# A change to a kernel

A Trainium2 kernel in Tile. Each change is traced through the code before it is run; then its result is given, and at the end why.

## The inputs

From the reference program:

~~~python
D_MODEL = 2048
BATCH = 1
SEQ = 256
DEPTH = 2
N_A_LAYERS = DEPTH // 2
N_B_LAYERS = DEPTH - N_A_LAYERS
GM_WIDTH = 2 * D_MODEL
GM_GROUPS = 16
GM_GROUP_DIM = GM_WIDTH // GM_GROUPS
CHUNK = 128
N_HEADS = 16
QK_NOPE_DIM = 128
QK_ROPE_DIM = 64
V_HEAD_DIM = 128
Q_LORA_RANK = 512
KV_LORA_RANK = 512
ATTN_WIDTH = N_HEADS * V_HEAD_DIM
ROPE_THETA = 10000.0
Q_BLOCK = 128
EPS = 1e-6
kernel_name = "yoco_gmlp_mla_adaln_trunk"
_drawn_inputs = setup_inputs
def setup_inputs(seed: int = 0) -> dict:
    key = jax.random.key(seed)
    ks = iter(jax.random.split(key, 32))
    D = D_MODEL
    def nrm(shape, std):
        return std * jax.random.normal(next(ks), shape, jnp.float32)
    return {
        "x": nrm((BATCH, SEQ, D), 1.0),
        "c": nrm((BATCH, D), 1.0),
        "ada_w": nrm((DEPTH, D, 3 * D), 0.5 * D ** -0.5),
        "ada_b": nrm((DEPTH, 3 * D), 0.02),
        "norm_g": 1.0 + nrm((DEPTH, D), 0.02),
        "a_w_in": nrm((N_A_LAYERS, D, 3 * GM_WIDTH), D ** -0.5),
        "a_ln_g": 1.0 + nrm((N_A_LAYERS, GM_WIDTH), 0.02),
        "a_ln_b": nrm((N_A_LAYERS, GM_WIDTH), 0.02),
        "a_w_s": nrm((N_A_LAYERS, GM_GROUPS, CHUNK, CHUNK), CHUNK ** -0.5),
        "a_b_s": 1.0 + nrm((N_A_LAYERS, GM_GROUPS, CHUNK), 0.1),
        "a_w_out": nrm((N_A_LAYERS, GM_WIDTH, D), GM_WIDTH ** -0.5),
        "kv_ada_w": nrm((D, 2 * D), 0.5 * D ** -0.5),
        "kv_ada_b": nrm((2 * D,), 0.02),
        "kv_norm_g": 1.0 + nrm((D,), 0.02),
        "kv_w_dkv": nrm((D, KV_LORA_RANK + QK_ROPE_DIM), D ** -0.5),
        "kv_g_kva": 1.0 + nrm((KV_LORA_RANK,), 0.02),
        "kv_w_ukv": nrm((KV_LORA_RANK, N_HEADS * (QK_NOPE_DIM + V_HEAD_DIM)), KV_LORA_RANK ** -0.5),
        "kv_g_kn": 1.0 + nrm((QK_NOPE_DIM,), 0.02),
        "kv_g_kr": 1.0 + nrm((QK_ROPE_DIM,), 0.02),
        "b_w_in": nrm((N_B_LAYERS, D, Q_LORA_RANK + ATTN_WIDTH), D ** -0.5),
        "b_g_qa": 1.0 + nrm((N_B_LAYERS, Q_LORA_RANK), 0.02),
        "b_w_uq": nrm((N_B_LAYERS, Q_LORA_RANK, N_HEADS * (QK_NOPE_DIM + QK_ROPE_DIM)), Q_LORA_RANK ** -0.5),
        "b_g_qn": 1.0 + nrm((N_B_LAYERS, QK_NOPE_DIM), 0.02),
        "b_g_qr": 1.0 + nrm((N_B_LAYERS, QK_ROPE_DIM), 0.02),
        "b_w_out": nrm((N_B_LAYERS, ATTN_WIDTH, D), ATTN_WIDTH ** -0.5),
    }
def setup_inputs(seed=0):
    import zlib
    import numpy as np
    out = dict(_drawn_inputs(seed))
    spreads = {}
    factors = {'ada_b': 3.776,
     'norm_g': 8.0,
     'a_ln_g': 8.0,
     'a_ln_b': 8.0,
     'a_b_s': 3.811,
     'kv_ada_b': 8.0,
     'kv_norm_g': 8.0,
     'kv_g_kva': 22.108,
     'kv_g_kn': 24.571,
     'kv_g_kr': 31.771,
     'b_g_qa': 8.0,
     'b_g_qn': 26.149,
     'b_g_qr': 34.051}
    for name, (base, spread) in spreads.items():
        noise = np.random.default_rng([zlib.crc32(name.encode()), seed]).standard_normal(out[name].shape)
        drawn = base * np.exp(spread * noise) if base else spread * noise
        out[name] = __import__('jax').numpy.asarray(drawn.astype(out[name].dtype))
    for name, factor in factors.items():
        out[name] = (out[name] * factor).astype(out[name].dtype)
    return out
~~~

## The kernel

This version passes the check below.

~~~python
from collections import deque
from contextlib import ExitStack, nullcontext
import concourse.bass as bass
import concourse.tile as tile
from concourse import mybir
from concourse._compat import with_exitstack
from concourse.masks import make_identity
F32 = mybir.dt.float32
F32R = mybir.dt.float32r
AF = mybir.ActivationFunctionType
ALU = mybir.AluOpType
AX = mybir.AxisListType
PSUM = bass.MemoryType.PSUM
P = 128
D = 2048
S = 256
NT = S // P
GW = 2 * D
GROUPS = 16
DN = 128
DR = 64
DV = 128
R = 512
EPS = 1e-6
KD = D // P
NB = 1024
NEG = -3.0e38
VEC_COLS = ["norm_g0", "norm_g1", "kv_norm_g", "kva", "qa", "gqn", "gkn", "bs", "bsh0", "bsc0", "bga0", "bsh1", "bsc1", "bga1", "bshk", "bsck"]
VEC_W = [KD, KD, KD, R // P, R // P, 1, 1, GROUPS] + 8 * [KD]
DQ = DN + DR
SCALE = float(DQ) ** -0.5
STAGES = (1, 1, 2, 2, 2)
TAIL = 1
AQ = 0.8
BQ = 0.75
EARLY = 4
MM = 4
BANKS = ({"mb": 2, "aux": 2}, {"mb": 1, "aux": 3}, {"tr": 1, "aux": 3})
SCRATCH = {"a": 4, "b": 4, "pair": 4, "h": 2, "sq": 2, "rm": 2}
LEAD = 1
RAW = 4
FIRST = 1
STOP = 13
START = 3
CQ = 0.3
BQ2 = 0.75
CUT = 4
FQ = 0.5
QLEAD = 1
OQ = 0.7
class Banks:
    def __init__(self, tc):
        self.tc, self.phase, self.ctx = tc, -1, ExitStack()
        self.mm = self.ctx.enter_context(tc.tile_pool(name="psm", bufs=MM, space=PSUM))
        self.sub = ExitStack()
        self.next()
    def next(self):
        self.sub.close()
        self.phase += 1
        self.n = -1
        self.split = BANKS[self.phase]
        self.pool = self.sub.enter_context(self.tc.tile_pool(name=f"ps{self.phase}", bufs=1, space=PSUM))
    def close(self):
        self.sub.close()
        self.ctx.close()
    def tile(self, tag, name):
        if tag == "mm":
            self.n += 1
            if self.n % (MM + self.split.get("mb", 0)) < MM:
                return self.mm.tile([P, 512], F32, tag=tag, name=name)
            tag = "mb"
        tag = tag if tag in self.split else "aux"
        return self.pool.tile([P, 512], F32, tag=tag, name=name, bufs=self.split[tag])
@with_exitstack
def trunk_kernel(ctx: ExitStack, tc: tile.TileContext, a: dict, out: bass.AP):
    nc = tc.nc
    ctx.enter_context(tc.manual_schedule(engines={nc.sync.engine}))
    const = ctx.enter_context(tc.tile_pool(name="const", bufs=1))
    big = ctx.enter_context(tc.tile_pool(name="big", bufs=13))
    wraw = ctx.enter_context(tc.tile_pool(name="wraw", bufs=RAW))
    wsp = ctx.enter_context(tc.tile_pool(name="wsp", bufs=4))
    tmp = ctx.enter_context(tc.tile_pool(name="tmp", bufs=2))
    sml = ctx.enter_context(tc.tile_pool(name="sml", bufs=4))
    banks = Banks(tc)
    ctx.callback(banks.close)
    def slot(name, dtype=F32):
        return big.tile([P, 2048], dtype, tag="big", name=name)
    def scratch(shape, name, tag="a", dtype=F32):
        return tmp.tile(shape, dtype, tag=tag, name=name, bufs=SCRATCH[tag])
    def bank(name, tag="aux"):
        return banks.tile(tag, name)
    crow = slot("crow")
    nc.sync.dma_start(crow[0:1, :], a["c"])
    xt = []
    for t in range(NT):
        x_sb = slot(f"x{t}")
        nc.sync.dma_start(x_sb, a["x"][t * P:(t + 1) * P, :])
        xt.append(x_sb)
    vec = const.tile([P, sum(VEC_W)], F32, name="vec")
    nc.sync.dma_start(vec, a["vecs"])
    col, o = {}, 0
    for n, w in zip(VEC_COLS, VEC_W):
        col[n] = vec[:, o:o + w]
        o += w
    s_b = slot("s_b")
    nc.scalar.activation(crow[0:1, :], crow[0:1, :], AF.Silu)
    nc.gpsimd.partition_broadcast(s_b, crow[0:1, :])
    ident = const.tile([P, P], F32, name="ident")
    make_identity(nc, ident)
    nhalf = const.tile([P, 4], F32, name="nhalf")
    nc.vector.memset(nhalf, -0.5)
    def rstd_of(ms, n, scale=1.0):
        t = sml.tile([P, 4], F32, tag="rs0", name="rs0")
        r = sml.tile([P, 4], F32, tag="rs1", name="rs1")
        nc.vector.tensor_scalar(out=t[:, :n], in0=ms, scalar1=scale, scalar2=EPS, op0=ALU.mult, op1=ALU.add)
        nc.gpsimd.tensor_tensor(out=r[:, :n], in0=t[:, :n], in1=nhalf[:, :n], op=ALU.pow)
        return r[:, :n]
    def squares(dst, src, tag="sq", scale=1.0):
        j = scratch([P, src.shape[-1]], "sq", tag)
        nc.scalar.activation(j, src, AF.Square, scale=scale, accum_out=dst)
    def rms_rstd(pieces):
        n = len(pieces)
        ss = sml.tile([P, 4], F32, tag="ss4", name="ss4")
        for i, p in enumerate(pieces):
            squares(ss[:, i:i + 1], p, "a")
        return rstd_sum(ss, n, sum(p.shape[-1] for p in pieces))
    def rstd_sum(ss, n, width):
        if n > 1:
            sq = sml.tile([P, 1], F32, tag="ss1", name="ss1")
            nc.vector.tensor_reduce(out=sq, in_=ss[:, :n], axis=AX.X, op=ALU.add)
        else:
            sq = ss[:, 0:1]
        return rstd_of(sq, 1, 1.0 / width)
    def split(src, hi, lo):
        nc.scalar.copy(hi, src)
        nc.vector.tensor_tensor(out=lo, in0=src, in1=hi.bitcast(F32), op=ALU.subtract)
    hold = [None]
    class Ada:
        def __init__(self, name, w, c0):
            self.w, self.c0, self.k, self.name = w, c0, 0, name
            self.col = const.tile([P, KD], F32, name="col_" + name)
        def step(self):
            k, n = self.k, self.name
            r0 = self.c0 + k * P
            t = wraw.tile([P, D], F32, tag="raw", name="araw")
            nc.sync.dma_start(t, self.w[r0:r0 + P, :])
            o = self.col[:, k:k + 1]
            parts = CUT if n == "ga1" else 1
            acc, w = col["b" + n][:, k:k + 1], D // parts
            for i in range(parts):
                c = slice(i * w, (i + 1) * w)
                dst = o if i == parts - 1 else sml.tile([P, 1], F32, tag="part", name="part")
                with tc.issue_after(hold[0].ins) if hold[0] else nullcontext():
                    nc.vector.tensor_tensor_reduce(out=t[:, c], in0=t[:, c], in1=s_b[:, c], scale=1.0, scalar=acc, op0=ALU.mult, op1=ALU.add, accum_out=dst)
                acc = dst
            if n.startswith("sc"):
                g = col[{"sc0": "norm_g0", "sc1": "norm_g1", "sck": "kv_norm_g"}[n]][:, k:k + 1]
                nc.vector.scalar_tensor_tensor(out=o, in0=o, scalar=1.0, in1=g, op0=ALU.add, op1=ALU.mult)
            self.k += 1
    ada_w, kvw = a["ada_wT"], a["kv_ada_wT"]
    ada = {
        "sh0": Ada("sh0", ada_w[0], 0), "sc0": Ada("sc0", ada_w[0], D), "ga0": Ada("ga0", ada_w[0], 2 * D),
        "sh1": Ada("sh1", ada_w[1], 0), "sc1": Ada("sc1", ada_w[1], D), "ga1": Ada("ga1", ada_w[1], 2 * D),
        "shk": Ada("shk", kvw, 0), "sck": Ada("sck", kvw, D),
    }
    background = [n for k in range(KD) for n in ("ga0",)] + [n for k in range(KD) for n in ("sh1", "sc1")] + \
                 [n for k in range(KD) for n in ("shk", "sck")] + [n for k in range(KD) for n in ("ga1",)]
    quota = [0.0]
    def bg(amount):
        quota[0] += amount
        while quota[0] >= 1.0 and background:
            quota[0] -= 1.0
            ada[background.pop(0)].step()
    def bg_until(left):
        while len(background) > left:
            ada[background.pop(0)].step()
    class Gate:
        def __init__(self, n):
            self.ada, self.rows, self.done = ada[n], None, set()
        def piece(self, i):
            if self.rows is None:
                self.rows = slot("gate")
            g = self.rows[:, i * 512:(i + 1) * 512]
            if i not in self.done:
                self.done.add(i)
                while self.ada.k < 4 * i + 4:
                    ada[background.pop(0)].step()
                p = bank("px")
                for j in range(4):
                    nc.tensor.transpose(p[:, j * P:(j + 1) * P], self.ada.col[:, 4 * i + j:4 * i + j + 1].broadcast_to([P, P]), ident)
                nc.scalar.copy(g, p)
            return g
    class Norm:
        def __init__(self, xt, name):
            self.xt = xt
            self.ts = [slot(f"{name}T{i}") for i in range(2)]
            self.st = [sml.tile([P, 4], F32, tag="st4", name="st4") for _ in range(NT)]
            self.rb, self.name = None, name
        def sums(self, t, q):
            squares(self.st[t][:, q:q + 1], self.xt[t][:, q * 512:(q + 1) * 512], "a")
        def flip(self, t, q):
            p = bank("px")
            for j in range(4):
                nc.tensor.transpose(p[:, j * P:(j + 1) * P], self.xt[t][:, (q * 4 + j) * P:(q * 4 + j + 1) * P], ident)
            dst = self.ts[q // 2].rearrange("p (k t) -> p k t", t=S)[:, (q % 2) * 4:(q % 2) * 4 + 4, t * P:(t + 1) * P]
            nc.scalar.copy(dst, p.rearrange("p (k t) -> p k t", t=P))
        def rows(self, t):
            for q in range(4):
                self.sums(t, q)
            r = rstd_sum(self.st[t], 4, D)
            for q in range(4):
                x = self.xt[t][:, q * 512:(q + 1) * 512]
                nc.vector.tensor_scalar_mul(x, x, r)
                self.flip(t, q)
        def chunk(self, t, q):
            self.sums(t, q)
            self.flip(t, q)
        def finish(self, t):
            if self.rb is None:
                self.rb = const.tile([P, S], F32, name=self.name + "rb")
            r = rstd_sum(self.st[t], 4, D)
            p = bank("px")
            nc.tensor.transpose(p[:, :P], r.broadcast_to([P, P]), ident)
            nc.scalar.copy(self.rb[:, t * P:(t + 1) * P], p[:, :P])
        def scale(self, k0, k1, t0=0, t1=S):
            x = self.ts[k0 // 8].rearrange("p (k t) -> p k t", t=S)[:, k0 % 8:(k1 - 1) % 8 + 1, t0:t1]
            rb = self.rb[:, t0:t1].unsqueeze(1).broadcast_to([P, k1 - k0, t1 - t0])
            nc.vector.tensor_tensor(out=x, in0=x, in1=rb, op=ALU.mult)
        def h(self, n, k, hi, lo, t0=0, t1=S):
            src = self.ts[k // 8][:, (k % 8) * S + t0:(k % 8) * S + t1]
            h = scratch([P, S], "h", "h")[:, :t1 - t0]
            nc.scalar.activation(h, src, AF.Identity, scale=ada["sc" + n].col[:, k:k + 1], bias=ada["sh" + n].col[:, k:k + 1])
            nc.scalar.copy(hi, h)
            return nc.vector.tensor_tensor(out=lo, in0=h, in1=hi.bitcast(F32), op=ALU.subtract)
    def small_pair():
        return [scratch([P, 2, S], g, "pair", F32R) for g in ("shi", "slo")]
    class H:
        def __init__(self, name):
            self.s = [[slot(f"{name}{'hl'[w]}{i}", F32R) for i in range(2)] for w in range(2)]
        def at(self, w, k):
            return self.s[w][k // 8][:, (k % 8) * S:(k % 8 + 1) * S]
        def lhs(self, kk):
            return lambda c, w: self.at(w, 2 * kk + c)
    def load_split(w, kk, n, nk=2):
        raw = wraw.tile([P, nk, n], F32, tag="raw", name="raw")
        nc.sync.dma_start(raw, w[kk * nk * P:(kk + 1) * nk * P, :].rearrange("(c p) n -> p c n", p=P))
        per = max(1, NB // n) if n < NB else 1
        parts = []
        for c0 in range(0, nk, per):
            hi = wsp.tile([P, per, n], F32R, tag="hi", name="hi")
            lo = wsp.tile([P, per, n], F32R, tag="lo", name="lo")
            split(raw[:, c0:c0 + per, :], hi, lo)
            parts += [(hi[:, c, :], lo[:, c, :]) for c in range(per)]
        return parts
    def mms(ps, t, lh, wt, widths, first, last, apart=False):
        offs = [sum(widths[:i]) for i in range(len(widths))]
        for some in ([[i] for i in range(len(widths))] if apart else [range(len(widths))]):
            for c, (hi, lo) in enumerate(wt):
                for which, rhss in ((0, (hi, lo)), (1, (hi,))):
                    lt = lh(c, which)[:, t * P:(t + 1) * P]
                    for rhs in rhss:
                        for i in some:
                            nc.tensor.matmul(ps[i][:, :widths[i]], lhsT=lt, rhs=rhs[:, offs[i]:offs[i] + widths[i]],
                                             start=(first and c == 0 and which == 0 and rhs is hi),
                                             stop=(last and c == len(wt) - 1 and which == 1))
    later = deque()
    def drive(items):
        items = iter(items)
        nxt = next(items, None)
        ready = nxt[0]() if nxt else None
        while nxt:
            cur, got = nxt, ready
            nxt = next(items, None)
            late = len(cur) > 3
            if nxt and not late:
                ready = nxt[0]()
            cur[1](got)
            if nxt and late:
                ready = nxt[0]()
            cur[2]()
            if later:
                later.popleft()()
    class Block:
        def __init__(self, lhs, w, nkk, widths, evac):
            self.lhs, self.w, self.nkk, self.widths, self.evac = lhs, w, nkk, widths, evac
            self.n = sum(widths)
            self.ps = None
            self.first = None
        def prepare(self, kk):
            return lambda: (load_split(self.w, kk, self.n), self.lhs(kk))
        def compute(self, kk, last=False):
            def f(got):
                fresh = self.ps is None
                if fresh:
                    if self.first:
                        self.first()
                    self.ps = [[bank("pm", "mm") for _ in self.widths] for _ in range(NT)]
                for t in range(NT):
                    mms(self.ps[t], t, got[1], got[0], self.widths, fresh, last or kk == self.nkk - 1)
            return f
        def close(self, evac=None, t=None):
            for t_ in range(NT) if t is None else (t,):
                for i, wd in enumerate(self.widths):
                    (evac or self.evac)(t_, i, self.ps[t_][i][:, :wd])
            if t is None:
                self.ps = None
        def items(self, quota=0.0, tail=0, after=None, before=None, then=None, start=0, stop=99):
            n = self.nkk - tail
            for kk in range(n):
                def post(kk=kk):
                    if kk == self.nkk - 1:
                        self.close()
                    if start <= kk < stop:
                        bg(quota)
                yield self.prepare(kk), self.compute(kk), post
            if tail:
                kks = range(n, self.nkk)
                def prep():
                    got = [self.prepare(kk)() for kk in kks]
                    if before:
                        before()
                    return got
                def comp(got):
                    for t in range(NT):
                        for j, kk in enumerate(kks):
                            mms(self.ps[t], t, got[j][1], got[j][0], self.widths, False, kk == self.nkk - 1, kk == self.nkk - 1)
                        self.close(t=t)
                        if after:
                            after(t)
                def post():
                    if then:
                        then()
                    bg(quota * tail if n < stop else 0.0)
                yield (prep, comp, post, "late") if then else (prep, comp, post)
    norm0 = Norm(xt, "x")
    for t in range(NT):
        norm0.rows(t)
    h0 = H("h")
    w_in = a["a_w_in"]
    vt = [slot(f"v{i}").rearrange("p (t n) -> p t n", t=NT) for i in range(4)]
    sz = [None] * 4
    ut = slot("u0").rearrange("p (t n) -> p t n", t=NT)
    vsum = const.tile([P, NT, 8], F32, name="vsum")
    vdev = const.tile([P, NT, 8], F32, name="vdev")
    def piece(tl, t, n):
        return tl[:, t, n * 512:(n + 1) * 512]
    def ev_v(i, t, n, ps):
        dst = piece(vt[i], t, n)
        nc.scalar.activation(dst, ps, AF.Gelu_apprx_tanh, accum_out=vsum[:, t, i * 2 + n:i * 2 + n + 1])
    def ev_z(i, t, n, ps):
        nc.scalar.activation(piece(sz[i], t, n), ps, AF.Silu)
    def uz(i, t, n, ps):
        u = scratch([P, 512], "ug")
        nc.scalar.activation(u, ps, AF.Gelu_apprx_tanh)
        y = piece(sz[i], t, n)
        nc.vector.tensor_tensor(out=y, in0=y, in1=u, op=ALU.mult)
    def in_block(which, i, evac):
        c0 = {"u": 0, "v": GW, "z": 2 * GW}[which] + i * NB
        return Block(h0.lhs, w_in[:, c0:c0 + NB], KD // 2, [512, 512], evac)
    sz[0] = slot("sz0").rearrange("p (t n) -> p t n", t=NT)
    blocks = [[in_block("v", i, None), vt[i], lambda t, n, ps, i=i: ev_v(i, t, n, ps)] for i in range(4)]
    blocks.append([in_block("z", 0, None), sz[0], lambda t, n, ps: ev_z(0, t, n, ps)])
    blocks.append([in_block("u", 0, None), ut, lambda t, n, ps: uz(0, t, n, ps)])
    def modulate(k):
        ada["sh0"].step()
        ada["sc0"].step()
        norm0.h("0", k, h0.at(0, k), h0.at(1, k))
    spilled = set()
    def spill(b, part):
        seen = b in spilled
        spilled.add(b)
        def ev(t, n, ps):
            p = piece(part, t, n)
            if seen:
                nc.vector.tensor_tensor(out=p, in0=ps, in1=p, op=ALU.add)
            else:
                nc.scalar.copy(p, ps)
        b.close(ev)
    def settle(b, part, fin):
        def ev(t, n, ps):
            p = piece(part, t, n)
            nc.vector.tensor_tensor(out=p, in0=ps, in1=p, op=ALU.add)
            fin(t, n, p)
        b.close(ev)
    vr = []
    def v_stats():
        for t in range(NT):
            mu = const.tile([P, 2], F32, name=f"vmu{t}")
            var = sml.tile([P, 1], F32, tag="vvar", name="vvar")
            nc.vector.tensor_reduce(out=mu[:, 0:1], in_=vsum[:, t], axis=AX.X, op=ALU.add)
            nc.vector.tensor_scalar_mul(mu[:, 0:1], mu[:, 0:1], 1.0 / GW)
            nc.vector.tensor_scalar_mul(mu[:, 1:2], mu[:, 0:1], -1.0)
            for i in range(8):
                j = scratch([P, 512], "vj", "a")
                nc.scalar.activation(j, piece(vt[i // 2], t, i % 2), AF.Square, bias=mu[:, 1:2], accum_out=vdev[:, t, i:i + 1])
            nc.vector.tensor_reduce(out=var, in_=vdev[:, t], axis=AX.X, op=ALU.add)
            vr.append((mu, rstd_of(var, 1, 1.0 / GW)))
    def startup():
        order, kk0 = blocks if len(STAGES) % 2 else blocks[::-1], 0
        for s, width in enumerate(STAGES):
            final = s == len(STAGES) - 1
            ahead = [] if final else list(range(2 * (kk0 + width), 2 * (kk0 + width + STAGES[s + 1])))
            n, total, given = 0, width * len(order), 0
            for bi, (b, part, fin) in enumerate(order):
                stay = not final and bi == len(order) - 1
                for j in range(width):
                    n += 1
                    want = min(len(ahead), -(-len(ahead) * (n + LEAD) // total))
                    ks, given = ahead[given:want], max(given, want)
                    def post(b=b, part=part, fin=fin, end=j == width - 1, stay=stay, final=final, ks=ks):
                        if end and final:
                            settle(b, part, fin)
                            if part is vt[3]:
                                v_stats()
                        elif end and not stay:
                            spill(b, part)
                        if final:
                            bg(FQ)
                        for k in ks:
                            modulate(k)
                    def prep(b=b, kk=kk0 + j, ks=range(FIRST, 2 * STAGES[0]) if n == 1 and s == 0 else ()):
                        got = b.prepare(kk)()
                        for k in ks:
                            modulate(k)
                        return got
                    yield prep, b.compute(kk0 + j, last=not stay and j == width - 1), post
            order = order[::-1]
            kk0 += width
    for k in range(FIRST):
        modulate(k)
    wsh = {}
    def spatial_weights():
        w = slot("wsT")
        nc.sync.dma_start(w, a["wsT"])
        wsh["T"] = w.rearrange("p (g t) -> p g t", t=P)
        nc.gpsimd.affine_select(out=wsh["T"], in_=wsh["T"], pattern=[[0, GROUPS], [1, P]], compare_op=ALU.is_ge, fill=0.0, base=0, channel_multiplier=-1)
    def ln_v(i, n):
        gb = []
        for w in ("a_ln_g", "a_ln_b"):
            row = scratch([1, 512], "lnrow", "b")
            c0 = i * NB + n * 512
            nc.sync.dma_start(row, a[w][:, c0:c0 + 512])
            g = scratch([P, 512], "lnb", "b")
            nc.gpsimd.partition_broadcast(g, row)
            gb.append(g)
        for t in range(NT):
            v = piece(vt[i], t, n)
            nc.vector.scalar_tensor_tensor(out=v, in0=v, scalar=vr[t][0][:, 0:1], in1=gb[0], op0=ALU.subtract, op1=ALU.mult)
            nc.vector.scalar_tensor_tensor(out=v, in0=v, scalar=vr[t][1], in1=gb[1], op0=ALU.mult, op1=ALU.add)
    yT = [None] * 4
    def mix(i, t, n):
        if yT[i] is None:
            yT[i] = slot(f"yT{i}").rearrange("p (f t) -> p f t", t=S)
        y = piece(sz[i], t, n)
        pmix = bank("pmix")
        for j in range(2):
            g = i * 4 + n * 2 + j
            nc.tensor.matmul(pmix[:, j * 256:(j + 1) * 256], lhsT=wsh["T"][:, g, :], rhs=piece(vt[i], t, n)[:, j * 256:(j + 1) * 256], start=True, stop=True)
        for j in range(2):
            g = i * 4 + n * 2 + j
            sl = slice(j * 256, (j + 1) * 256)
            nc.vector.scalar_tensor_tensor(out=y[:, sl], in0=pmix[:, sl], scalar=col["bs"][:, g:g + 1], in1=y[:, sl], op0=ALU.add, op1=ALU.mult)
        pt = bank("pt")
        for j in range(4):
            nc.tensor.transpose(pt[:, j * P:(j + 1) * P], y[:, j * P:(j + 1) * P], ident)
        nc.scalar.copy(yT[i][:, n * 4:n * 4 + 4, t * P:(t + 1) * P], pt.rearrange("p (f t) -> p f t", t=P))
    def rest_of_block(i):
        for n in range(2):
            later.append(lambda n=n: ln_v(i, n))
        for n in range(2):
            for t in range(NT):
                later.append(lambda n=n, t=t: mix(i, t, n))
    def gmlp():
        yield from startup()
        spatial_weights()
        attention_constants()
        rest_of_block(0)
        for i in range(1, 4):
            sz[i] = slot(f"sz{i}").rearrange("p (t n) -> p t n", t=NT)
            b = in_block("z", i, lambda t, n, ps, i=i: ev_z(i, t, n, ps))
            if i == 1:
                b.first = banks.next
            yield from b.items(AQ)
            yield from in_block("u", i, lambda t, n, ps, i=i: uz(i, t, n, ps)).items(AQ)
            rest_of_block(i)
        yield from project()
    def lhs_split(src2):
        def f(kk):
            hi, lo = small_pair()
            split(src2(kk), hi, lo)
            return lambda c, w: (hi, lo)[w][:, c, :]
        return f
    x1 = [slot(f"x1_{t}") for t in range(NT)]
    def residual(dst, x, c0, ps, gate):
        nc.vector.tensor_tensor(out=dst, in0=ps, in1=gate.piece(c0 // 512), op=ALU.mult)
        nc.vector.tensor_tensor(out=dst, in0=dst, in1=x, op=ALU.add)
    norm1 = Norm(x1, "z")
    gate0 = Gate("ga0")
    def project():
        for n in range(4):
            later.append(lambda n=n: gate0.piece(n))
        for i in range(2):
            xr = {}
            def ev_o(t, n, ps, i=i, xr=xr):
                c0 = i * NB + n * 512
                residual(x1[t][:, c0:c0 + 512], xr[t, n], c0, ps, gate0)
                norm1.chunk(t, 2 * i + n)
            def fetch(i=i, xr=xr):
                for t in range(NT):
                    for n in range(2):
                        c0 = i * NB + n * 512
                        xr[t, n] = scratch([P, 512], "xr", "b")
                        nc.sync.dma_start(xr[t, n], a["x"][t * P:(t + 1) * P, c0:c0 + 512])
            b = Block(lhs_split(lambda kk: yT[kk // 4][:, (kk % 4) * 2:(kk % 4) * 2 + 2, :]), a["a_w_out"][:, i * NB:(i + 1) * NB], GW // P // 2, [512, 512], ev_o)
            yield from b.items(AQ, tail=TAIL, after=early1 if i else None, then=late1 if i else None, before=fetch, stop=STOP if i else 99)
    at = {}
    def attention_constants():
        cs = scratch([P, NT, DR], "cs", "h")
        nc.sync.dma_start(cs, a["rope"])
        gr = scratch([P, 2, DR], "gr", "h")
        nc.sync.dma_start(gr, a["g_rope"].partition_broadcast(P))
        rc = const.tile([P, 2, NT, DR], F32, name="rc")
        rs = const.tile([P, 2, NT, DR], F32, name="rs")
        mask = const.tile([P, S], F32, name="mask")
        gqk = const.tile([P, 1], F32, name="gqk")
        nc.gpsimd.memset(mask, 0.0)
        nc.gpsimd.affine_select(out=mask[:, P:], in_=mask[:, P:], pattern=[[-1, P]], compare_op=ALU.is_ge, fill=NEG, base=0, channel_multiplier=1)
        for w in range(2):
            for t in range(NT):
                for h in range(2):
                    sl = slice(h * 32, (h + 1) * 32)
                    nc.gpsimd.tensor_tensor(out=rc[:, w, t, sl], in0=cs[:, t, 0:32], in1=gr[:, w, sl], op=ALU.mult)
                    nc.gpsimd.tensor_tensor(out=rs[:, w, t, sl], in0=cs[:, t, 32:64], in1=gr[:, w, sl], op=ALU.mult)
        nc.gpsimd.tensor_tensor(out=gqk, in0=col["gqn"], in1=col["gkn"], op=ALU.mult)
        at.update(rc=rc, rs=rs, mask=mask, gqk=gqk)
    def rope(dst, src, w, t, nh):
        c = at["rc"][:, w, t:t + 1, :].broadcast_to([P, nh, DR])
        s = at["rs"][:, w, t:t + 1, :].broadcast_to([P, nh, DR])
        m = scratch([P, nh, DR], "rm", "rm")
        nc.vector.tensor_tensor(out=m, in0=src, in1=s, op=ALU.mult)
        nc.vector.tensor_tensor(out=dst, in0=src, in1=c, op=ALU.mult)
        nc.vector.tensor_tensor(out=dst[:, :, 0:32], in0=dst[:, :, 0:32], in1=m[:, :, 32:64], op=ALU.subtract)
        nc.vector.tensor_tensor(out=dst[:, :, 32:64], in0=dst[:, :, 32:64], in1=m[:, :, 0:32], op=ALU.add)
    rinv = const.tile([P, NT, 16], F32, name="rinv")
    krT = const.tile([P, S], F32, name="krT")
    lat, szb, yb = {}, {}, {}
    gate1 = Gate("ga1")
    w_b = a["b_w_in"]
    def early1(t):
        norm1.finish(t)
        if "h" not in at:
            at["h"] = H("g")
        h1 = at["h"]
        norm1.scale(0, EARLY, t * P, (t + 1) * P)
        for k in range(EARLY):
            hold[0] = norm1.h("1", k, h1.at(0, k)[:, t * P:(t + 1) * P], h1.at(1, k)[:, t * P:(t + 1) * P], t * P, (t + 1) * P)
    def late1():
        h1 = at["h"]
        for k in range(EARLY, KD):
            if k % 4 == 0:
                norm1.scale(k, k + 4)
            norm1.h("1", k, h1.at(0, k), h1.at(1, k))
    def lhs_h1(kk):
        return lambda c, w: at["h"].at(w, 2 * kk + c)
    def latent(which, t, pieces, gname):
        r = rms_rstd(pieces)
        cn = scratch([P, R], "cn")
        o = 0
        for p in pieces:
            n = p.shape[-1]
            nc.scalar.activation(cn[:, o:o + n], p, AF.Identity, scale=r)
            o += n
        p = bank("px", "tr")
        for j in range(4):
            nc.tensor.transpose(p[:, j * P:(j + 1) * P], cn[:, j * P:(j + 1) * P], ident)
        if which not in lat:
            lat[which] = slot("lat" + which, F32R).rearrange("p (w k t) -> p w k t", w=2, t=S)
        lt = lat[which]
        h = scratch([P, 4, P], "hl")
        for j in range(4):
            nc.vector.tensor_scalar_mul(h[:, j, :], p[:, j * P:(j + 1) * P], col[gname][:, j:j + 1])
        split(h, lt[:, 0, :, t * P:(t + 1) * P], lt[:, 1, :, t * P:(t + 1) * P])
    def z_block(i):
        def ev(t, n, ps):
            if i not in szb:
                szb[i] = slot(f"szb{i}").rearrange("p (t n) -> p t n", t=NT)
            nc.scalar.activation(piece(szb[i], t, n), ps, AF.Silu)
        return Block(lhs_h1, w_b[:, R + i * NB:R + (i + 1) * NB], KD // 2, [512, 512], ev)
    def lhs_k(kk):
        while ada["sck"].k < 2 * kk + 2:
            ada[background.pop(0)].step()
        hi, lo = small_pair()
        for c in range(2):
            norm1.h("k", 2 * kk + c, hi[:, c, :], lo[:, c, :])
        return lambda c, w: (hi, lo)[w][:, c, :]
    half = {}
    def ev_dkv(t, n, ps):
        if n == 0:
            half[t] = ps
            return
        w = R - 288
        latent("kv", t, [half[t], ps[:, 0:w]], "kva")
        kr = ps[:, w:w + DR]
        r = rms_rstd([kr])
        kn = scratch([P, 1, DR], "kn")
        nc.scalar.activation(kn[:, 0, :], kr, AF.Identity, scale=r)
        kd = scratch([P, 2, DR], "kd")
        rope(kd[:, 0:1, :], kn, 1, t, 1)
        nc.vector.tensor_copy(kd[:, 1, :], kd[:, 0, :])
        p = bank("px", "tr")
        nc.tensor.transpose(p[:, :P], kd.rearrange("p a b -> p (a b)"), ident)
        hold[0] = nc.vector.tensor_copy(krT[:, t * P:(t + 1) * P], p[:, :P])
    def lhs_lat(which):
        return lambda c, w: lat[which][:, w, c, :]
    pairs = [None] * 8
    def head_rstd(ms, n):
        r = sml.tile([P, 4], F32, tag="hr", name="rs1")
        nc.vector.tensor_scalar_add(ms[:, :n], ms[:, :n], EPS)
        nc.gpsimd.tensor_tensor(out=r[:, :n], in0=ms[:, :n], in1=nhalf[:, :n], op=ALU.pow)
        return r
    def keys(i):
        def prep():
            return load_split(a["kv_w_ukv"][:, i * 512:(i + 1) * 512], 0, 512, 4)
        def comp(wt):
            pairs[i]["pk"] = [bank("pk", "mm") for _ in range(NT)]
            for t in range(NT):
                mms([pairs[i]["pk"][t]], t, lhs_lat("kv"), wt, [512], True, True)
        def post():
            kT, vv = pairs[i]["kT"], pairs[i]["vv"]
            for t in range(NT):
                pv = pairs[i]["pk"][t].rearrange("p (h d) -> p h d", d=DN + DV)
                ss = sml.tile([P, 2], F32, tag="ss", name="ssk")
                for j in range(2):
                    squares(ss[:, j:j + 1], pv[:, j, 0:DN], scale=DN ** -0.5)
                nc.vector.tensor_copy(vv[:, t, :, :], pv[:, :, DN:])
                rn = head_rstd(ss, 2)
                kt = scratch([P, 2, DN], "kt")
                p = bank("px", "tr")
                for j in range(2):
                    nc.scalar.activation(kt[:, j, :], pv[:, j, 0:DN], AF.Identity, scale=rn[:, j:j + 1])
                    nc.tensor.transpose(p[:, j * P:(j + 1) * P], kt[:, j, :], ident)
                nc.scalar.copy(kT[:, :, t * P:(t + 1) * P], p[:, :2 * P].rearrange("p (h s) -> p h s", s=P))
            later.append(lambda: attend(2 * i))
            later.append(lambda: attend(2 * i + 1))
            bg(CQ)
        return prep, comp, post
    def queries(i):
        def prep():
            return load_split(a["b_w_uq"][:, i * 2 * DQ:(i + 1) * 2 * DQ], 0, 2 * DQ, 4)
        def comp(wt):
            s = slot("pair")
            pairs[i] = dict(kT=s[:, 0:512].rearrange("p (h s) -> p h s", s=S), vv=s[:, 512:1024].rearrange("p (t h d) -> p t h d", t=NT, d=DV),
                            qT=s[:, 1024:1536].rearrange("p (h s) -> p h s", s=S), qrT=s[:, 1536:1792])
            pairs[i]["pq"] = [bank("pq", "mm") for _ in range(NT)]
            for t in range(NT):
                mms([pairs[i]["pq"][t]], t, lhs_lat("q"), wt, [2 * DQ], True, True)
        def post():
            qT, qrT = pairs[i]["qT"], pairs[i]["qrT"]
            for t in range(NT):
                pv = pairs[i]["pq"][t][:, :2 * DQ].rearrange("p (h d) -> p h d", d=DQ)
                ss = sml.tile([P, 4], F32, tag="ssq", name="ssq")
                for j in range(2):
                    squares(ss[:, j:j + 1], pv[:, j, 0:DN], scale=DN ** -0.5)
                    squares(ss[:, 2 + j:3 + j], pv[:, j, DN:], scale=DR ** -0.5)
                rn = head_rstd(ss, 4)
                qt = scratch([P, 2, DQ], "qt")
                for j in range(2):
                    nc.scalar.activation(qt[:, j, 0:DN], pv[:, j, 0:DN], AF.Identity, scale=rn[:, j:j + 1])
                    nc.scalar.activation(qt[:, j, DN:], pv[:, j, DN:], AF.Identity, scale=rn[:, 2 + j:3 + j])
                qro = scratch([P, 2, DR], "qro")
                rope(qro, qt[:, :, DN:], 0, t, 2)
                p = bank("px", "tr")
                for j in range(2):
                    nc.tensor.transpose(p[:, j * P:(j + 1) * P], qt[:, j, 0:DN], ident)
                nc.tensor.transpose(p[:, 2 * P:3 * P], qro.rearrange("p a b -> p (a b)"), ident)
                nc.scalar.activation(qT[:, :, t * P:(t + 1) * P], p[:, :2 * P].rearrange("p (h s) -> p h s", s=P), AF.Identity, scale=at["gqk"])
                nc.vector.tensor_copy(qrT[:, t * P:(t + 1) * P], p[:, 2 * P:3 * P])
            bg(CQ)
        return prep, comp, post
    TQ = ((0, P), (P, P + S))
    def attend(h):
        i, j = divmod(h, 2)
        kT, vv, qT, qrT = (pairs[i][n] for n in ("kT", "vv", "qT", "qrT"))
        pS = bank("pS")
        pb = j * DR
        for t, (c0, c1) in enumerate(TQ):
            nk = c1 - c0
            nc.tensor.matmul(pS[:, c0:c1], lhsT=qT[:, j, t * P:(t + 1) * P], rhs=kT[:, j, 0:nk], start=True, stop=False)
            nc.tensor.matmul(pS[:, c0:c1], lhsT=qrT[pb:pb + DR, t * P:(t + 1) * P], rhs=krT[pb:pb + DR, 0:nk], start=False, stop=True)
        pr = scratch([P, P + S], "pr", "b")
        mx = sml.tile([P, 4], F32, tag="mx", name="mx")
        for t, (c0, c1) in enumerate(TQ):
            nc.vector.tensor_tensor_reduce(out=pr[:, c0:c1], in0=pS[:, c0:c1], in1=at["mask"][:, S - (c1 - c0):], scale=-SCALE, scalar=3.4e38, op0=ALU.add, op1=ALU.min, accum_out=mx[:, t:t + 1])
        sm = sml.tile([P, NT], F32, tag="sm", name="sm")
        for t, (c0, c1) in enumerate(TQ):
            nc.scalar.activation(pr[:, c0:c1], pr[:, c0:c1], AF.Exp, bias=mx[:, t:t + 1], scale=-1.0, accum_out=sm[:, t:t + 1])
        nc.vector.reciprocal(rinv[:, :, h], sm)
        pT = bank("pT")
        pO = (pT[:, 0:P], pT[:, P:2 * P])
        for b in range(3):
            nc.tensor.transpose(pT[:, b * P:(b + 1) * P], pr[:, b * P:(b + 1) * P], ident)
        pts = scratch([P, P + S], "pts", "b")
        nc.vector.tensor_copy(pts, pT[:, :P + S])
        nc.tensor.matmul(pO[0], lhsT=pts[:, 0:P], rhs=vv[:, 0, j, :], start=True, stop=True)
        nc.tensor.matmul(pO[1], lhsT=pts[:, P:2 * P], rhs=vv[:, 0, j, :], start=True, stop=False)
        nc.tensor.matmul(pO[1], lhsT=pts[:, 2 * P:3 * P], rhs=vv[:, 1, j, :], start=False, stop=True)
        for t in range(NT):
            y = szb[h // 8][:, t, (h % 8) * DV:(h % 8 + 1) * DV]
            nc.vector.scalar_tensor_tensor(out=y, in0=pO[t], scalar=rinv[:, t, h:h + 1], in1=y, op0=ALU.mult, op1=ALU.mult)
        if j == 0:
            return
        if i // 4 not in yb:
            yb[i // 4] = [slot(f"yb{'hl'[w]}{i // 4}", F32R).rearrange("p (f t) -> p f t", t=S) for w in range(2)]
        p = bank("px")
        for jj in range(2):
            for t in range(NT):
                hh = (2 * i + jj) % 8
                nc.tensor.transpose(p[:, jj * S + t * P:jj * S + (t + 1) * P], szb[i // 4][:, t, hh * DV:(hh + 1) * DV], ident)
        split(p.rearrange("p (j t) -> p j t", t=S), *[y[:, (i % 4) * 2:(i % 4) * 2 + 2, :] for y in yb[i // 4]])
    def ev_out(t, n, ps, i):
        c0 = i * NB + n * 512
        r = scratch([P, 512], "res")
        residual(r, x1[t][:, c0:c0 + 512], c0, ps, gate1)
        nc.scalar.dma_start(out[t * P:(t + 1) * P, c0:c0 + 512], r)
    def attention():
        yield from z_block(0).items(BQ, start=START)
        yield from Block(lhs_h1, w_b[:, 0:R], KD // 2, [512], lambda t, n, ps: latent("q", t, [ps], "qa")).items(BQ2)
        b = z_block(1)
        b.first = banks.next
        yield from b.items(BQ)
        yield from Block(lhs_k, a["kv_w_dkv"], KD // 2, [288, 288], ev_dkv).items()
        for i in range(8 + QLEAD):
            if i < 8:
                yield queries(i)
            if i >= QLEAD:
                yield keys(i - QLEAD)
        for i in range(2):
            b = Block(lambda kk: lambda c, w: yb[kk // 4][w][:, (kk % 4) * 2 + c, :], a["b_w_out"][:, i * NB:(i + 1) * NB], KD // 2, [512, 512], lambda t, n, ps, i=i: ev_out(t, n, ps, i))
            yield from b.items(OQ, tail=TAIL if i else 0)
    def everything():
        yield from gmlp()
        yield from attention()
    drive(everything())
def _inputs(inp):
    import numpy as np
    def cols(v):
        return np.asarray(v).reshape(-1, P).T
    f = {k: np.asarray(v) for k, v in inp.items()}
    arrays = {
        "x": f["x"][0], "c": f["c"], "ada_wT": f["ada_w"].transpose(0, 2, 1), "a_w_in": f["a_w_in"][0],
        "a_ln_g": f["a_ln_g"], "a_ln_b": f["a_ln_b"], "a_w_out": f["a_w_out"][0],
        "kv_ada_wT": f["kv_ada_w"].T, "kv_w_dkv": f["kv_w_dkv"],
        "kv_w_ukv": f["kv_w_ukv"], "b_w_in": f["b_w_in"][0], "b_w_uq": f["b_w_uq"][0], "b_w_out": f["b_w_out"][0],
        "wsT": f["a_w_s"][0].transpose(2, 0, 1).reshape(P, GROUPS * P),
        "vecs": np.concatenate([cols(f["norm_g"][0]), cols(f["norm_g"][1]), cols(f["kv_norm_g"]),
                                cols(f["kv_g_kva"]), cols(f["b_g_qa"][0]), cols(f["b_g_qn"][0]), cols(f["kv_g_kn"]),
                                f["a_b_s"][0].T] + [cols(f["ada_b"][i, j * D:(j + 1) * D]) for i in range(2) for j in range(3)]
                               + [cols(f["kv_ada_b"][j * D:(j + 1) * D]) for j in range(2)], axis=1),
        "g_rope": np.stack([f["b_g_qr"][0], f["kv_g_kr"]])[None],
    }
    pos = np.arange(S, dtype=np.float32)
    inv = (np.float32(10000.0) ** (-np.arange(0, DR, 2, dtype=np.float32) / np.float32(DR))).astype(np.float32)
    ang = pos[:, None] * inv[None, :]
    arrays["rope"] = np.concatenate([np.cos(ang), np.sin(ang)], axis=1).astype(np.float32).reshape(NT, P, DR).transpose(1, 0, 2)
    return {k: np.ascontiguousarray(v) for k, v in arrays.items()}
def kernel(**inputs):
    import concourse.bacc as _bacc
    from concourse.bass_utils import run_bass_kernel_spmd as _run
    arrays = _inputs(inputs)
    nc = _bacc.Bacc("TRN2", target_bir_lowering=False, num_devices=1)
    aps = {k: nc.dram_tensor(f"in_{k}", v.shape, mybir.dt.from_np(v.dtype), kind="ExternalInput").ap() for k, v in arrays.items()}
    out = nc.dram_tensor("out_0", (S, D), F32, kind="ExternalOutput").ap()
    with tile.TileContext(nc, schedule_with_timeline_sim=True) as tc:
        trunk_kernel(tc, aps, out)
    r = _run(nc, [{f"in_{k}": v for k, v in arrays.items()}], core_ids=[0])
    return r.results[0]["out_0"].reshape(1, S, D)
~~~

## The check

Each version is built for the chip and then run in the instruction-level simulator with its race detector on. The run must end, and the outputs must be finite and agree with the reference within bounds. A version can fail by a data race, a semaphore race, a deadlock, NaN or inf, wrong values, a read of memory that it has not written, or a refusal by the build. The simulator fills memory that was never written with NaN and refuses most reads of bytes that still belong to an earlier tile. Tile gives a tile its slot at its first write; tiles of one tag take their slots in the order in which the code first writes them, while other ready work may be reordered; a deadlock over slots is found when the kernel is built.

## Change 1, to the kernel above

~~~diff
--- before.py
+++ after.py
@@ -35,7 +35,7 @@
 BQ = 0.75
 EARLY = 4
 MM = 4
-BANKS = ({"mb": 2, "aux": 2}, {"mb": 1, "aux": 3}, {"tr": 1, "aux": 3})
+BANKS = ({"mb": 2, "aux": 2}, {"mb": 1, "aux": 3}, {"mq": 2, "tr": 1, "aux": 1}, {"tr": 1, "aux": 3})
 SCRATCH = {"a": 4, "b": 4, "pair": 4, "h": 2, "sq": 2, "rm": 2}
 LEAD = 1
 RAW = 4
@@ -46,7 +46,7 @@
 BQ2 = 0.75
 CUT = 4
 FQ = 0.5
-QLEAD = 1
+ORDER = "qdqdqdqdqdqddqdq"
 OQ = 0.7
 class Banks:
     def __init__(self, tc):
@@ -613,6 +613,7 @@
     def lhs_lat(which):
         return lambda c, w: lat[which][:, w, c, :]
     pairs = [None] * 8
+    qs = {}
     def head_rstd(ms, n):
         r = sml.tile([P, 4], F32, tag="hr", name="rs1")
         nc.vector.tensor_scalar_add(ms[:, :n], ms[:, :n], EPS)
@@ -622,6 +623,11 @@
         def prep():
             return load_split(a["kv_w_ukv"][:, i * 512:(i + 1) * 512], 0, 512, 4)
         def comp(wt):
+            if i == 0:
+                banks.next()
+            s = slot("kv") if i % 2 == 0 else pairs[i - 1]["s"]
+            c0 = i % 2 * 1024
+            pairs[i].update(s=s, kT=s[:, c0:c0 + 512].rearrange("p (h s) -> p h s", s=S), vv=s[:, c0 + 512:c0 + 1024].rearrange("p (t h d) -> p t h d", t=NT, d=DV))
             pairs[i]["pk"] = [bank("pk", "mm") for _ in range(NT)]
             for t in range(NT):
                 mms([pairs[i]["pk"][t]], t, lhs_lat("kv"), wt, [512], True, True)
@@ -648,10 +654,12 @@
         def prep():
             return load_split(a["b_w_uq"][:, i * 2 * DQ:(i + 1) * 2 * DQ], 0, 2 * DQ, 4)
         def comp(wt):
-            s = slot("pair")
-            pairs[i] = dict(kT=s[:, 0:512].rearrange("p (h s) -> p h s", s=S), vv=s[:, 512:1024].rearrange("p (t h d) -> p t h d", t=NT, d=DV),
-                            qT=s[:, 1024:1536].rearrange("p (h s) -> p h s", s=S), qrT=s[:, 1536:1792])
-            pairs[i]["pq"] = [bank("pq", "mm") for _ in range(NT)]
+            if i % 4 == 0:
+                qs[i // 4] = slot("qT").rearrange("p (i h s) -> p i h s", h=2, s=S)
+            if i == 0:
+                qs["r"] = slot("qrT").rearrange("p (i s) -> p i s", s=S)
+            pairs[i] = dict(qT=qs[i // 4][:, i % 4], qrT=qs["r"][:, i])
+            pairs[i]["pq"] = [bank("pq", "mq") for _ in range(NT)]
             for t in range(NT):
                 mms([pairs[i]["pq"][t]], t, lhs_lat("q"), wt, [2 * DQ], True, True)
         def post():
@@ -728,15 +736,14 @@
         b = z_block(1)
         b.first = banks.next
         yield from b.items(BQ)
-        yield from Block(lhs_k, a["kv_w_dkv"], KD // 2, [288, 288], ev_dkv).items()
-        for i in range(8 + QLEAD):
-            if i < 8:
-                yield queries(i)
-            if i >= QLEAD:
-                yield keys(i - QLEAD)
+        mixed = {"q": [queries(i) for i in range(8)], "d": list(Block(lhs_k, a["kv_w_dkv"], KD // 2, [288, 288], ev_dkv).items())}
+        for n in ORDER:
+            yield mixed[n].pop(0)
+        for i in range(8):
+            yield keys(i)
         for i in range(2):
             b = Block(lambda kk: lambda c, w: yb[kk // 4][w][:, (kk % 4) * 2 + c, :], a["b_w_out"][:, i * NB:(i + 1) * NB], KD // 2, [512, 512], lambda t, n, ps, i=i: ev_out(t, n, ps, i))
-            yield from b.items(OQ, tail=TAIL if i else 0)
+            yield from b.items(OQ, tail=1, before=lambda i=i: [gate1.piece(2 * i + n) for n in range(2)])
     def everything():
         yield from gmlp()
         yield from attention()
~~~

### Trace

1. Hunks in order.
- `BANKS` gains a phase `{"mq": 2, "tr": 1, "aux": 1}` at index 2; the old third split becomes index 3. Touches PSUM pools `ps2`, `ps3`.
- `QLEAD` is replaced by `ORDER`, 16 letters.
- `qs = {}` is added.
- `keys.comp`: `banks.next()` at i = 0; a `big` slot "kv" per two pairs; `kT`, `vv` at column `i % 2 * 1024`.
- `queries.comp`: `big` slots "qT" (i = 0, 4) and "qrT" (i = 0); `pq` moves from tag "mm" to "mq".
- `attention`: queries and dkv items interleaved, then eight `keys`; both output blocks get `tail=1` and a `before` calling `gate1.piece`.

2. PSUM space. `psm` holds MM = 4 banks. Phase 2 adds 2 + 1 + 1 = 4, phase 3 adds 1 + 3 = 4: 8 each. `banks.next` runs in `__init__` (0), z block 1 of gmlp (1), `z_block(1)` (2), `keys(0).comp` (3): four calls, four entries.

3. `ORDER` is q d q d q d q d q d q d d q d q: 8 q and 8 d. `items()` with tail 0 yields 8 items; `list()` only builds closures. Both lists empty exactly.

4. Phase 2 "mm" ring. `z_block(1)` takes 4; dkv takes 2 × 2 = 4 at d0 and holds them to d7's `self.close()`. Do the queries need one of them? They take "mq", which is in the split: two tiles per query, read out in that query's `post`, so q(i+1) waits only on earlier code. "tr" has one slot, written then read inside each t. "aux" in phase 2 has no user: `latent` and `ev_dkv` use "tr". q7 is last, its `post` precedes `keys(0).comp`, and `later` is empty until `keys(0).post`, so no `ps2` tile is used after the pool closes.

5. Shapes. "qT" as `p (i h s)`: 4 × 2 × 256 = 2048; `[:, i % 4]` is [P, 2, 256] as before. "qrT": 8 × 256 = 2048. kv slot: i = 0 uses 0:512 and 512:1024, i = 1 uses 1024:1536 and 1536:2048; i = 7 takes `pairs[6]["s"]`, set by `update(s=s`. `attend` reads `kT`, `vv` after `keys(i).post` writes both t, `qT`, `qrT` after `queries(i).post`, `krT` after d7. Every read has a writer under the same tile.

6. `lhs_k` for d0 now runs as the prefetch during q0: it steps the background until `ada["sck"].k` reaches 2, before `norm1.h("k", ...)`. The order shk, sck per k covers the bias column. `lat["kv"]` is written in d7's `post`; `keys(0).comp` comes two items later. Closed.

7. Timing of `later`. `keys(i).post` appends two attends and `drive` pops one per item. After keys(i), attend(i) is traced: keys0 → attend 0, keys7 → attend 7. Eight remain: attends 8..15 pop after output items kk = 0..7 of block 0. The passing code had two items per pair; the drain is now late.

8. Output block 0 reads `yb[kk // 4][w][:, (kk % 4) * 2 + c, :]` lazily in `compute(kk)`. Pair kk's part is written by attend(2kk + 1).
- kk = 0..3 need attends 1, 3, 5, 7: all traced by keys7.
- After kk0: attend 8; kk1: attend 9 (creates `yb[1]`, pair 4); kk2: 10; kk3: 11 (pair 5); kk4: 12; kk5: 13 (pair 6); kk6: 14.
- compute kk4 needs attend 9, kk5 needs 11, kk6 needs 13: each traced earlier.
- With `tail=1`, n = 7, and kk = 7 is the tail item. Its `comp` needs attend 15. In `drive` the order is prefetch, `cur[1](got)`, `cur[2]()`, then `later.popleft()()`. After kk6's item the pop is the 15th overall: pops after keys0..7 give attends 0..7, pops after kk0..kk6 give 8..14. Attend 15 is popped only after the tail item's `comp` and `post`.

9. Recount of the start. Is `later` empty before keys0, so keys0's own pop is attend 0? `post` appends before the pop of the same item, and the earlier entries (`rest_of_block`, `gate0.piece`) drained during `project`. So 8 + 7 = 15 pops precede the tail `comp`: attends 0..14. In the passing code: items q0, q1, k0, q2, k1, …, q7, k6, k7; k6 pops 12, k7 pops 13, then kk0 pops 14 and kk1 pops 15, long before kk7.

10. What the tail reads. kk = 7: `yb[1][w][:, 6 + c, :]`, columns 1536:2048. The only writer is `split(p..., y[:, (i % 4) * 2:(i % 4) * 2 + 2, :])` with i = 7, reached only when j = 1; attend 14 leaves at `if j == 0: return`. So the matmuls in `mms(self.ps[t], t, got[j][1], ...)` are traced before the write. Tile's dependencies follow trace order, so the later `split` waits on the read as write-after-read and the read sees unwritten columns of `yb[1]`. The tile exists (attend 9 wrote columns 0:512), so no KeyError arises and it has a slot. All 13 `big` slots have been used by earlier tiles, so those bytes still belong to an earlier tile, which the simulator refuses.

11. Does a slot deadlock on `big` (13) come first? Live in the mixed phase: `s_b`, x1 ×2, `norm1.ts` ×2, latq, szb0, szb1 = 8; the four "g" slots free after `z_block(1)`. Adding qT0, qrT, qT1, latkv gives 12. After d7 `ts` ×2 free, after q7 latq frees: 9 (`s_b`, x1 ×2, szb ×2, qT ×2, qrT, latkv).
- keys0: kv0 → 10; attend 1 (after keys1): yb0 ×2 → 12.
- keys2: kv1 → 13; attend 3 (after keys3) is kv0's last reader → 12.
- keys4: kv2 → 13.
- keys6 `post` writes kv3; kv1's readers are attends 4..7, attend 7 traced after keys7. A fourteenth slot is wanted.
What can free one? `s_b` frees after the last ga1 step, latkv after keys7's matmuls, qT0, szb0 and kv1 after attend 7. Attends 6 and 7 read only pairs[3], and are ready work that Tile may reorder ahead; they take "aux" banks and scratch "b", "a" is not used by them, and keys6/7 use "tr", "a", "sq". `sml` tags differ. Attend 6, 7 need no new `big` slot (`yb[0]` exists). `manual_schedule` lists only the sync queue. So the slot can be freed without a cycle; a build deadlock is possible only if this trace has missed one.

12. The `before` hook: `gate1.piece(0..1)` forces ga1 steps to k = 8, takes an "aux" bank of phase 3 and the "gate" slot, by then with latkv, qT0, szb0, kv1 freed. The columns are written before the transposes. In block 1 pieces 2, 3 force k = 16; the background holds those steps. `then` is None, so the tail is not "late". No fault here.

13. Ranking. The read of `yb[1]` columns 1536:2048 in block 0's tail before attend 15 is certain on every schedule. The slot shortage at kv3 has a way out through reordering of attends 6 and 7, so a build deadlock ranks as possible only. The forecast is a refused read of bytes not yet written by their tile.

Verdict before the run: it reads memory that it has not written, or goes out of bounds (chance of passing: 3 in 100).

### Result

The version read memory that it had not written, or went out of bounds.

~~~text
RuntimeError: Attempt to read data for sbuf tensor ybh1_9001 (id: 1651) accessed memory that's potentially conflicting with
  - qT_6871 (line 87, id: 1170)
~~~

## Trying a fix

Steps 8 to 10 found it: `ybh1_9001` is the hi tile of `yb[1]`, read by block 0's tail before attend 15 fills columns 1536:2048. Those bytes still count as those of `qT_6871`, a `slot("qT")` tile. The repair must supply attend 15 before the tail `comp`.

~~~diff
--- before.py
+++ after.py
@@ -647,6 +647,9 @@
                     nc.tensor.transpose(p[:, j * P:(j + 1) * P], kt[:, j, :], ident)
                 nc.scalar.copy(kT[:, :, t * P:(t + 1) * P], p[:, :2 * P].rearrange("p (h s) -> p h s", s=P))
-            later.append(lambda: attend(2 * i))
-            later.append(lambda: attend(2 * i + 1))
+            if i == 7:
+                later.append(lambda: [attend(h) for h in (14, 15)])
+            else:
+                later.append(lambda: attend(2 * i))
+                later.append(lambda: attend(2 * i + 1))
             bg(CQ)
         return prep, comp, post
~~~

Fifteen entries now meet fifteen pops before the tail `comp`: the last, after kk6, traces attends 14 and 15, so every column of `yb[1]` is written first. Earlier pops keep their places. Attend 15 needs no new `big` slot, and two attends fill the four `b` scratch buffers. The failing version built, so the slot shortage of step 11 had a way out; a changed schedule or a fault later in the output blocks is the remaining risk. Chance of passing: 88 in 100.

The patched version passed the check.

The run confirms that tracing attend 15 before the tail `comp` cures the fault; the patched version was not run on a chip. No part of the change is undone. Given up is the separate turn of attend 15 after the tail item: attends 14 and 15 are now traced back to back after kk6. Block 0's `before` hook could drain `later` instead, also ahead of that `comp`.

## Why change 1 failed

The rule is that a deferred writer must be traced before the first item that reads its columns, and `drive` runs only one `later` entry per item. Yielding the eight `keys` back to back sets the fault off; `tail=1` does not, since an ordinary item for kk = 7 would also precede the sixteenth pop. Before the change, alternating `queries` and `keys` items let attend 15 pop after kk = 1.

A chip would be harmed (not run): by the code, output columns 0:1024 would take stale bytes in place of heads 14 and 15.

The trace in hindsight. Steps 8 to 10 decided the case.

Step 11 is false in "Attends 6 and 7 read only pairs[3]": they also read `krT`, `at["mask"]` and `szb[0]`, all written earlier, so its conclusion stands. Its slot counts 8, 9 and 13 recount correctly. The 12 of the mixed phase is too high: the two `norm1.ts` slots are last read by `lhs_k` in d3's and d7's prefetches, the first before qT1 and the second before latkv is first written, so that phase peaks at 10. Its close left the build open; both the failing and the patched version were built without a deadlock over slots.

Steps 6 and 12 overstate the forced background steps. The `bg` quotas come to 83 of the 96 steps before q0, so `sck` is already complete when `lhs_k` runs. They reach 92 (ga1 at k = 12) at block 0's `before` hook and pass 96 by block 1's. Nothing is forced there, and "the background holds those steps" is false; the conclusions of both steps stand.

To carry over. When a change reorders or regroups the items of a driver loop that drains a deferred queue one entry per item, count pushes and pops to the last entry. Check that each deferred writer is traced before the first item that reads its columns.
